# A change to a kernel

A Trainium2 kernel in raw Bass. Each change is traced through the code before it is run; then its result is given, and at the end why.

## The inputs

From the reference program:

~~~python
D_MODEL = 1024
BATCH = 1
SEQ = 1024
DEPTH = 1
ATTN_HEADS = 4
HEAD_DIM = 64
V_DIM = 2 * HEAD_DIM
ATTN_WIDTH = ATTN_HEADS * V_DIM
QK_WIDTH = ATTN_HEADS * 2 * HEAD_DIM
POOL_WINDOWS = (2, 4, 8, 16)
POOL_GROUPS = len(POOL_WINDOWS)
POOL_GROUP_DIM = 128
POOL_WIDTH = POOL_GROUPS * POOL_GROUP_DIM
N_BRANCHES = 2
GATE_WIDTH = N_BRANCHES * D_MODEL
IN_COLS = 2 * QK_WIDTH + ATTN_WIDTH + POOL_WIDTH + GATE_WIDTH
D_FF = 4 * D_MODEL
BLOCK_Q = 128
EPS = 1e-6
NEG_BIG = -1e30
kernel_name = "hybrid_diffattn_pool_gated_block"
_drawn_inputs = setup_inputs
def setup_inputs(seed: int = 0) -> dict:
    key = jax.random.key(seed)
    ks = jax.random.split(key, 20)
    f = jnp.float32
    nrm = lambda k, shape, s: jax.random.normal(k, shape, f) * s
    return {
        "x": jax.random.normal(ks[0], (BATCH, SEQ, D_MODEL), f),
        "norm1_g": 1.0 + nrm(ks[1], (DEPTH, D_MODEL), 0.1),
        "w_in": nrm(ks[2], (DEPTH, D_MODEL, IN_COLS), D_MODEL ** -0.5),
        "b_gate": nrm(ks[3], (DEPTH, GATE_WIDTH), 0.1),
        "q_norm_g": 1.0 + nrm(ks[4], (DEPTH, HEAD_DIM), 0.1),
        "k_norm_g": 1.0 + nrm(ks[5], (DEPTH, HEAD_DIM), 0.1),
        "lam_params": nrm(ks[6], (DEPTH, 4, HEAD_DIM), 0.1),
        "subln_g": 1.0 + nrm(ks[7], (DEPTH, V_DIM), 0.1),
        "pool_w": nrm(ks[8], (DEPTH, POOL_GROUPS, POOL_GROUP_DIM, POOL_GROUP_DIM), POOL_GROUP_DIM ** -0.5),
        "pool_scale": 1.0 + nrm(ks[9], (DEPTH, POOL_WIDTH), 0.1),
        "w_up_attn": nrm(ks[10], (DEPTH, ATTN_WIDTH, D_MODEL), ATTN_WIDTH ** -0.5),
        "w_up_pool": nrm(ks[11], (DEPTH, POOL_WIDTH, D_MODEL), POOL_WIDTH ** -0.5),
        "w_o": nrm(ks[12], (DEPTH, D_MODEL, D_MODEL), D_MODEL ** -0.5),
        "norm2_g": 1.0 + nrm(ks[13], (DEPTH, D_MODEL), 0.1),
        "w_mlp_in": nrm(ks[14], (DEPTH, D_MODEL, D_FF), D_MODEL ** -0.5),
        "w_mlp_out": nrm(ks[15], (DEPTH, D_FF, D_MODEL), D_FF ** -0.5),
    }
def setup_inputs(seed=0):
    import zlib
    import numpy as np
    out = dict(_drawn_inputs(seed))
    spreads = {}
    factors = {}
    for name, (base, spread) in spreads.items():
        noise = np.random.default_rng([zlib.crc32(name.encode()), seed]).standard_normal(out[name].shape)
        drawn = base * np.exp(spread * noise) if base else spread * noise
        out[name] = __import__('jax').numpy.asarray(drawn.astype(out[name].dtype))
    for name, factor in factors.items():
        out[name] = (out[name] * factor).astype(out[name].dtype)
    return out
~~~

## The kernel

This version passes the check below. Parts that the changes do not touch are left out, as marked.

~~~python
from contextlib import ExitStack
import concourse.bass as bass
from concourse import mybir
F32 = mybir.dt.float32
F32R = mybir.dt.float32r
ALU = mybir.AluOpType
ACT = mybir.ActivationFunctionType
AX = mybir.AxisListType
P = 128
KB = 1024
def trunk_layer(nc, x, norm1_g, w_in, b_gate, q_norm_g, k_norm_g, lam_params, subln_g,
                pool_w, pool_scale, w_up_attn, w_up_pool, w_o, norm2_g, w_mlp_in, w_mlp_out, y):
    _, SEQ, D = x.shape
    HEAD = q_norm_g.shape[1]
    VDIM = subln_g.shape[1]
    HEADS = w_up_attn.shape[1] // VDIM
    GROUPS = pool_w.shape[1]
# ... lines 18 to 22 left out
    T = SEQ // P
    KD = D // P
# ... lines 25 to 27 left out
    QK_COLS = HEADS * 2 * HEAD
    K0, V0 = QK_COLS, 2 * QK_COLS
    X0 = V0 + HEADS * VDIM
    G0 = X0 + GROUPS * P
    HALVES = (slice(0, HT), slice(HT, SEQ))
    ALL = slice(None)
    x_rows = x.rearrange("b (t p) d -> (b t) p d", p=P)
    y_rows = y.rearrange("b (t p) d -> (b t) p d", p=P)
    w_in_v = w_in.rearrange("l (k p) c -> (l p) k c", p=P)
# ... lines 37 to 42 left out
    with ExitStack() as ctx:
        BASE = 1152
        arena_used = []
        def at(name, kb, shape, dt=F32):
            off = BASE + int(kb * KB)
            size = 4
            for n in shape[1:]:
                size *= n
            arena_used.append(off + size)
            return nc.alloc_sbuf_tensor_at(name, shape, dt, offset=off)
        def both(name, kb, shape, apart):
            return (at(name + "_hi", kb, shape, F32R), at(name + "_lo", kb + apart, shape, F32R))
        featT = both("featT", 0, [P, KD, SEQ], 32)
        attnT = both("attnT", 64, [P, HEADS, SEQ], 16)
        h_row = [at(f"h_row{i}", 68 + 4 * i, [P, D]) for i in range(2)]
        g1_row = at("g1_row", 76, [P, D])
# ... lines 59 to 71 stand in the diff
        o_sum = [at(f"o_sum{i}", 212.5 + 0.5 * i, [P, P]) for i in range(2)]
        o_square = at("o_square", 213.5, [P, P])
        attn_norm = [at(f"attn_norm{i}", 214 + 0.5 * i, [P, P]) for i in range(2)]
        mixT = both("mixT", 96, [P, GROUPS, SEQ], 16)
# ... lines 76 to 81 left out
        LOW, HIGH = slice(0, HT), slice(HT, SEQ)
        GP = 2 * D // (2 * P)
        QG4 = KD // 2
        TOP, BOTTOM = slice(0, QG4), slice(QG4, KD)
# ... lines 86 to 134 left out
        o_raw = [[at(f"o_raw{i}_{j}", kb, [P, 4, HT]) for j, kb in enumerate(places)] for i, places in enumerate(O_PLACES)]
        o_lo = [[at(f"o_lo{i}_{j}", kb, [P, 4, HT], F32R) for j, kb in enumerate(places)] for i, places in enumerate(O_PLACES)]
        o11_lo = at("o11_lo", 184, [P, 4, HT], F32R)
        o22_lo = at("o22_lo", 208, [P, 4, HT], F32R)
        p7_acc = at("p7_acc", 208, [P, QN, HT])
# ... lines 140 to 145 stand in the diff
        BLOCK = 1024
        raw = [at(f"raw{i}", 192 + 4 * i, [P, BLOCK]) for i in range(4)]
        slot_hi = at("slot_hi", 160, [P, 4, BLOCK], F32R)
        slot_lo = at("slot_lo", 176, [P, 4, BLOCK], F32R)
        more_hi = at("more_hi", 64, [P, 4, BLOCK], F32R)
        more_lo = at("more_lo", 80, [P, 4, BLOCK], F32R)
        slots = [(slot_hi[:, i], slot_lo[:, i]) for i in range(4)]
        slots += [(more_hi[:, i], more_lo[:, i]) for i in range(4)]
        ident = at("ident", 216, [P, P])
        mask = at("mask", 217, [P, P])
        N_ROWS = 2 * D // P + GROUPS + 3
        vec_rows = at("vec_rows", 218, [N_ROWS, P])
# ... lines 158 to 164 left out
        neg_half, lam_sum, lam_exp, neg_lam, k_scale, sub_scale = sm(0, 4), sm(4, 2), sm(6, 2), sm(8), sm(9), sm(10)
# ... lines 166 to 178 left out
        bank = ctx.enter_context(nc.psum_tensor("bank", [P, 8, 512], F32))
        PROJ, TA, TB, OUT = 4, 5, 6, 7
        sems = {}
        def sem(name):
            sems[name] = ctx.enter_context(nc.semaphore(name))
            return sems[name]
        passed = sem("passed")
        raw_in = [sem(f"raw_in{i}") for i in range(4)]
        x_in = [sem(f"x_in{i}") for i in range(4)]
        res_in = [sem(f"res_in{i}") for i in range(3)]
        res_out = [sem(f"res_out{i}") for i in range(3)]
        pair_in = [sem(f"pair_in{i}") for i in range(2)]
        u_out = [sem(f"u_out{i}") for i in range(7)]
        acc_in = [sem(f"acc_in{i}") for i in range(2)]
# ... lines 193 to 202 stand in the diff
         ta_full, ta_hi, ta_free, tb_full, tb_hi, tb_free, score_full, max_ready, exp_ready, recip_ready,
         coef_ready, w_tok_ready, out_full, out_part, out_free, a_squared, a_mean, a_inv, a_scaled,
         a_normed) = (sem(n) for n in (
             "proj_full", "proj_free", "qk_squared", "qk_summed", "qk_mean", "qk_inv", "qk_normed", "v_hi",
             "v_ready", "ta_full", "ta_hi", "ta_free", "tb_full", "tb_hi", "tb_free", "score_full",
             "max_ready", "exp_ready", "recip_ready", "coef_ready", "w_tok_ready", "out_full", "out_part",
             "out_free", "a_squared", "a_mean", "a_inv", "a_scaled", "a_normed"))
        masked = sem("masked")
# ... lines 211 to 230 left out
        def wait(eng, s, value):
            if not isinstance(value, int) or value > 0:
                eng.wait_ge(s, value)
        def apart(eng):
            eng.sem_inc(passed, 1)
        def steps(h):
            return 4 if isinstance(h, int) and h == HEADS else T
        def lagged(h, s, lag):
            there = s < steps(h) and not (isinstance(h, int) and (s < lag if h == 0 else h == HEADS and s >= lag))
            return there, (s - lag) % T, T * h + s - lag, (h if s >= lag else h - 1)
# ... lines 241 to 253 stand in the diff
            return wide_window[g][g % 2] if g in POOL_GROUPS else window[g]
        def first_bank(p, i):
            return PROJ if p == 0 else 2 * ((p - 1) % 2) + i
# ... lines 257 to 283 left out
        def tile_left(r):
# ... lines 285 to 292 left out
                return (a_merged, 2 * (6 + d) + i + 1) if i < 2 else (mix_split, 4 + 2 * d + i - 1)
# ... lines 294 to 300 stand in the diff
            else:
                eng.wait_ge(late_in[p - 6], 16)
        def gate_raw_loaded(eng, p):
            eng.wait_ge(raw_in[0], 16 * (RAW_LOADS[0] + p + 1))
        def up_loaded(eng, u):
            eng.wait_ge(raw_in[u % 2], 16 * (RAW_LOADS[u % 2] + (GP, 1)[u % 2] + u // 2 + 1))
# ... lines 307 to 314 left out
        def k4(ap, n):
            return ap.rearrange("p (k c) -> p k c", k=n)
# ... lines 317 to 353 left out
            return (o11_lo, o22_lo if c == 0 else b[3], o_t3_lo, o_t2_lo, o_t4_lo, b[1], b[2])[i]
# ... lines 355 to 378 stand in the diff
            sp.dma_start(vec_rows[SG:SG + 1, :], subln_g).then_inc(vec_in, 16)
            for r, g in ((QG, q_norm_g), (KG, k_norm_g)):
                for c in range(2):
# ... lines 382 to 398 stand in the diff
                else:
                    sp.wait_ge(first_done, 4 if p == 6 else 8)
                sp.dma_start(late_raw[p - 4][:], gate_cols(2 * p, P)).then_inc(raw_in[2 * p - 7] if p < 6 else late_in[p - 6], 16)
# ... lines 402 to 615 left out
        @block.gpsimd
# ... lines 617 to 629 stand in the diff
                pool.tensor_scalar(ms, ss, 1.0 / n_mean, EPS, ALU.mult, ALU.add).then_inc(mean_sem, 1)
                pool.wait_ge(mean_sem, mean_n)
                pool.tensor_tensor(out, ms, neg_half[:, 0:n], ALU.pow).then_inc(inv_sem, 1)
            def x_inverse(t, squared, mean, inv):
                inverse_root(x_ss[:, t:t + 1], D, x_ms[:, t:t + 1], x_rstd[:, t:t + 1], 1, squared, t + 1, mean, t + 1, inv)
            def output_scale(t, u):
                wait(pool, a_normed, u - 1)
# ... lines 637 to 654 stand in the diff
                    now, into = (xpT[:, g, :] if i == 0 else wide_window[g][(i - 1) % 2]), wide_window[g][i % 2]
                    if i == 0:
                        pool.wait_ge(gate_done, MIXER0 - 1)
                        pool.wait_ge(proj_free, BANK_USES * HEADS)
                    else:
                        pool.wait_ge(wide_step, wide_steps[g] + 2 * i)
                    pool.tensor_copy(into[:, 0:sh], now[:, 0:sh]).then_inc(wide_step, 1)
# ... lines 662 to 684 stand in the diff
                head(h)
            head(HEADS)
# ... lines 687 to 702 left out
        def _(act):
            def split_hi(number, r, loads, slot, used=None, used_n=0, width=BLOCK):
                act.wait_ge(raw_in[r], 16 * loads)
                if used is not None:
                    wait(act, used, used_n)
                nc.scalar.activation(slot[0][:, 0:width], raw[r][:, 0:width], ACT.Copy).then_inc(w_hi, 1)
            def x_square(t):
                act.wait_ge(x_in[t % 4], 16 * (t // 4 + 1))
                wait(act, x_squared, t)
                nc.scalar.activation(square1[:], x_tile[t % 4][:], ACT.Square,
                                     accum_out=x_ss[:, t:t + 1]).then_inc(x_squared, 1)
            def x_hi(t):
                for b in range(2):
                    act.wait_ge(xT_full, 2 * t + b + 1)
                    nc.scalar.activation(featT[0][:, 4 * b:4 * b + 4, t * P:(t + 1) * P],
                                         k4(bank[:, x_bank(t, b), :], 4), ACT.Copy).then_inc(xT_hi, 1)
            def take_projection(h, s):
                there, t, u, _ = lagged(h, s, 0)
# ... lines 721 to 728 stand in the diff
                    act.wait_ge(proj_free, use_of(h, t))
                    wait(act, qk_summed, u)
# ... lines 731 to 740 stand in the diff
                                     accum_out=exp_sum[t % 2][:, c:c + 1]).then_inc(exp_ready, 1)
            def take_pool(use, g, i):
                act.wait_ge(proj_full, use)
                apart(act)
                nc.scalar.activation(xpT[:, bass.ds(g, 1), i * HT:(i + 1) * HT], bank[:, PROJ:PROJ + 1, :],
                                     ACT.Copy).then_inc(proj_free, 1)
            def take_attn(t, of, n):
                act.wait_ge(ta_full, n)
                apart(act)
                nc.scalar.activation(attnT[0][:, bass.ds(of, 1), t * P:(t + 1) * P], bank[:, TA:TA + 1, 0:P],
                                     ACT.Copy, scale=sub_scale).then_inc(ta_hi, 1)
            def head(h, middle=None, late=None, between=None):
                first = isinstance(h, int) and h == 0
# ... lines 754 to 764 stand in the diff
                        wait(act, a_mean, u)
                        wait(act, a_squared, u)
                        nc.scalar.activation(o_square[:], o_sum[t % 2][:], ACT.Square, scale=recip[t % 4][:, 0:1],
                                             accum_out=a_ss).then_inc(a_squared, 1)
                    soft, ts, us, _ = lagged(h, s, 2)
                    there, t, u, _ = lagged(h, s, 3)
# ... lines 771 to 809 left out
                    there, t, u, _ = lagged(h, s, 3)
                    if there:
                        act.wait_ge(out_full, u + 1)
                        wait(act, out_free, u)
                        nc.scalar.activation(o_part[:], bank[:, OUT, P:2 * P], ACT.Copy).then_inc(out_part, 1)
                    there, t, u, of = lagged(h, s, 4)
                    if there and not (last and t == T - 1):
                        take_attn(t, of, ta + 1)
                        ta = ta + 1
# ... lines 819 to 845 stand in the diff
            def keep_first(p):
                act.wait_ge(first_done, 2 * p + 1)
                if p == 3:
                    act.wait_ge(a_normed, T * HEADS)
                    act.wait_ge(out_free, T * HEADS)
                    act.wait_ge(a_squared, T * HEADS)
# ... lines 852 to 918 left out
            def late(s):
                if s == 2:
# ... lines 921 to 928 stand in the diff
# ... lines 929 to 1095 left out
        def _(dve):
            def split_lo(number, r, slot, width=BLOCK):
                dve.wait_ge(w_hi, number)
                nc.vector.tensor_tensor(slot[1][:, 0:width], raw[r][:, 0:width], slot[0][:, 0:width],
                                        ALU.subtract).then_inc(w_ready, 1)
            def x_norm(t):
                dve.wait_ge(x_inv, t + 1)
                if t == 0:
                    dve.wait_ge(g1_in, 16)
                wait(dve, xT_full, 2 * (t - 1))
                nc.vector.scalar_tensor_tensor(h_row[t % 2][:], x_tile[t % 4][:], x_rstd[:, t:t + 1], g1_row[:],
                                               ALU.mult, ALU.mult).then_inc(h_ready, 1)
            def x_lo(t):
                for b in range(2):
                    dve.wait_ge(xT_hi, 2 * t + b + 1)
                    dst = (slice(None), slice(4 * b, 4 * b + 4), slice(t * P, (t + 1) * P))
# ... lines 1112 to 1118 stand in the diff
                nc.vector.tensor_tensor(lam_prod[:], pairs[:, :, 0, :], pairs[:, :, 1, :], ALU.mult).then_inc(lam_step, 1)
                dve.wait_ge(lam_step, 1)
                nc.vector.tensor_reduce(lam_sum, lam_prod[:], AX.X, ALU.add).then_inc(lam_step, 1)
                dve.wait_ge(lam_exped, 1)
                nc.vector.tensor_tensor(lam_diff, lam_exp[:, 1:2], lam_exp[:, 0:1], ALU.subtract).then_inc(lam_step, 1)
                dve.wait_ge(lam_step, 3)
                nc.vector.tensor_scalar(neg_lam, lam_diff, -LAMBDA_INIT, None, ALU.add).then_inc(lam_step, 1)
                dve.wait_ge(lam_step, 4)
                dve.wait_ge(vec_full, 1)
                nc.vector.tensor_copy(col[:], bank[:, OUT, 0:N_ROWS]).then_inc(col_ready, 1)
                dve.wait_ge(col_ready, 1)
                nc.vector.scalar_tensor_tensor(k_scale, col[:, QG:QG + 1], float(HEAD) ** -0.5, col[:, KG:KG + 1],
                                               ALU.mult, ALU.mult).then_inc(col_ready, 1)
                nc.vector.tensor_scalar(sub_scale, col[:, SG:SG + 1], 1.0 - LAMBDA_INIT, None,
                                        ALU.mult).then_inc(col_ready, 1)
                dve.wait_ge(col_ready, 3)
            def normalise_qk(h, s):
                there, t, u, _ = lagged(h, s, 1)
# ... lines 1137 to 1142 left out
            def sum_squares(h, s):
                there, t, u, _ = lagged(h, s, 0)
# ... lines 1145 to 1147 left out
            def take_attn(t, of, n):
                dve.wait_ge(ta_hi, n)
                nc.vector.scalar_tensor_tensor(attnT[1][:, bass.ds(of, 1), t * P:(t + 1) * P],
                                               bank[:, TA:TA + 1, 0:P], sub_scale,
                                               attnT[0][:, bass.ds(of, 1), t * P:(t + 1) * P],
                                               ALU.mult, ALU.subtract).then_inc(ta_free, 1)
            def head(h, middle=None, between=None):
                first = isinstance(h, int) and h == 0
# ... lines 1156 to 1166 stand in the diff
                        normalise_qk(h, s)
# ... lines 1168 to 1177 left out
                    there, t, u, _ = lagged(h, s, 3)
# ... lines 1179 to 1186 left out
                    there, t, u, _ = lagged(h, s, 3)
                    if there and t >= 4:
                        dve.wait_ge(ta_hi, ta + 1)
# ... lines 1190 to 1197 stand in the diff
                        nc.vector.tensor_scalar(attn_norm[t % 2][:], o_sum[t % 2][:], a_scale[t % 2], None,
                                                ALU.mult).then_inc(a_normed, 1)
                    there, t, u, _ = lagged(h, s, 2)
# ... lines 1201 to 1212 left out
                    there, t, u, _ = lagged(h, s, 1)
# ... lines 1214 to 1222 left out
                    there, t, u, _ = lagged(h, s, 3)
                    if there:
                        dve.wait_ge(out_part, u + 1)
                        nc.vector.tensor_tensor(o_sum[t % 2][:], bank[:, OUT, 0:P], o_part[:], ALU.add).then_inc(out_free, 1)
                    there, t, u, of = lagged(h, s, 4)
                    if there and not (last and t == T - 1):
                        take_attn(t, of, ta + 1)
# ... lines 1230 to 1253 stand in the diff
            step = [0]
# ... lines 1255 to 1259 left out
            def sums(g):
                if g == 0:
                    dve.wait_ge(gate_done, MIXER0)
                src = xpT[:, g, :]
                for i in range(g + 1):
                    sh = 1 << i
                    dst = window[g] if i == g else window[2]
# ... lines 1267 to 1269 left out
                    src = dst
            def means(g):
                w = 2 << g
                src = window_of(g)
# ... lines 1274 to 1420 left out
            def merged_lo(k, half, nth):
                dve.wait_ge(m_hi, nth)
                nc.vector.tensor_tensor(featT[1][:, k, half], mergedT[:, k, half], featT[0][:, k, half],
                                        ALU.subtract).then_inc(m_split, 1)
            def middle(s):
                if s == 2:
# ... lines 1427 to 1432 stand in the diff
                if s == 2:
                    side_add(3)
            head(HEADS, middle, between)
# ... lines 1436 to 1776 left out
        def _(pe):
            def passes(out, pairs, start=True, stop=True):
                steps = [(a, b) for (ah, al), (bh, bl) in pairs for a, b in ((ah, bh), (al, bh), (ah, bl))]
                for i, (a, b) in enumerate(steps):
                    mm = nc.tensor.matmul(out, a, b, start=start and i == 0, stop=stop and i == len(steps) - 1)
                return mm
            def cut(pair, *idx):
                return (pair[0][idx], pair[1][idx])
            def wblock(i, n=8):
                return (k4(slots[i][0], n), k4(slots[i][1], n))
            def x_transpose(t):
# ... lines 1788 to 1817 stand in the diff
                    mm = passes(bank[:, PROJ, :], [(cut(w, ALL, k), cut(featT, ALL, k, HALVES[i]))],
                                start=k == 0, stop=k == KD - 1)
                if KD - 1 in ks:
                    mm.then_inc(proj_full, 1)
            def weights_transpose(t, c):
                n = min(t + 1, 4) if c == 0 else t - 3
                b = TB if c == 0 else TA
                for k in range(n):
                    mm = nc.tensor.transpose(bank[:, b, k * P:(k + 1) * P],
                                             w_tok[:, (4 * c + k) * P:(4 * c + k + 1) * P], ident[:])
                return mm
            def first_products(p, ks):
                w = wblock(p) if p < 4 else (late_hi[p - 4], late_lo[p - 4])
                for i in range(2):
# ... lines 1832 to 1848 left out
                    mm = passes(bank[:, first_bank(p, i), :], [(cut(w, ALL, k), cut(featT, ALL, k, LOW)) for k in mine],
                                start=begins, stop=ends)
                    if ends:
                        mm.then_inc(first_done, 1)
            def scores(h, s, tb):
                there, t, u, _ = lagged(h, s, 2)
                if not there:
# ... lines 1856 to 1863 stand in the diff
                    p1 = min(n, p0 + 512)
                    for i in range(3):
                        for c in range(2):
                            rows = slice(c * HEAD, (c + 1) * HEAD)
                            a = (qT[0], qT[1], qT[0])[i][rows, t * P:(t + 1) * P]
                            b = (kT[0], kT[0], kT[1])[i][rows, p0:p1]
                            mm = nc.tensor.matmul(bank[:, 2 * c + p0 // 512, 0:p1 - p0], a, b, start=i == 0,
                                                  stop=i == 2)
                            if i == 2 and p1 == n:
                                mm.then_inc(score_full, 1)
            def head(h):
                first = isinstance(h, int) and h == 0
# ... lines 1876 to 1882 stand in the diff
                            pool_project(h - 1, 1, ks)
# ... lines 1884 to 1888 left out
                    scores_first = projects and s in (1, POOL_STEP + 1)
# ... lines 1890 to 1897 stand in the diff
                    if there:
                        pe.wait_ge(w_tok_ready, u + 1)
                        wait(pe, tb_free, tb)
# ... lines 1901 to 1904 left out
                    if there and t >= 4:
                        wait(pe, ta_free, ta)
# ... lines 1907 to 1909 left out
# ... lines 1910 to 1921 stand in the diff
                        wait(pe, tb_free, tb)
                        nc.tensor.transpose(bank[:, TB, 0:P], qk_norm[t % 2][:, 0:P], ident[:])
# ... lines 1924 to 1932 stand in the diff
# ... lines 1933 to 1936 left out
                            wide = (bank[:, OUT, 0:2 * P], hi, v_tok[:, k, :, :].rearrange("p a b -> p (a b)"))
                            narrow = (bank[:, OUT, 0:P], lo, v_tok[:, k, 0, :])
                            for i, m in enumerate((wide, narrow) if k == 0 else (narrow, wide)):
                                mm = nc.tensor.matmul(*m, start=k == 0 and i == 0, stop=k == t and i == 1)
                        mm.then_inc(out_full, 1)
                    there, t, u, _ = lagged(h, s, 4)
                    if there:
                        pe.wait_ge(a_normed, u + 1)
                        wait(pe, ta_free, ta)
                        nc.tensor.transpose(bank[:, TA, 0:P], attn_norm[t % 2][:], ident[:]).then_inc(ta_full, 1)
                        ta = ta + 1
                    if s == POOL_STEP and projects:
# ... lines 1949 to 1956 stand in the diff
            SIDES = (cut(featT, ALL, TOP, HIGH), cut(featT, ALL, BOTTOM, HIGH), side2, side3, side4)
# ... lines 1958 to 2126 left out
~~~

## The check

Each version is built for the chip and then run in the instruction-level simulator with its race detector on. The run must end, and the outputs must be finite and agree with the reference within bounds. A version can fail by a data race, a semaphore race, a deadlock, NaN or inf, wrong values, a read of memory that it has not written, or a refusal by the build. The simulator fills memory that was never written with NaN and refuses most reads of bytes that still belong to an earlier tile. The race detector takes semaphore waits and drains, with what follows from them, as order. Queue order serves between TensorE's matmuls and transposes, except in the row-tile case below; on another engine it does not order a compute instruction's write after an earlier compute instruction's read, whatever the distance. It also counts as data races, when nothing orders them, two engines on one PSUM bank and 32-partition quadrant, reads included; two matmuls from different row tiles of one tiling mode into one bank and quadrant; and two Pool instructions in which different Q7 cores both read or both write the same 16 partitions, the cores being counted from each operand's start partition. A wait on an engine's compute instruction covers its earlier compute instructions. Most reads of SBUF or PSUM bytes last written under another tensor's name are refused, padding included.

## Change 1, to the kernel above

~~~diff
--- before.py
+++ after.py
@@ -59,13 +59,15 @@
         square1 = at("square1", 84, [P, D])
         qT = both("qT", 96, [P, SEQ], 4)
         kT = both("kT", 104, [P, SEQ], 4)
+        v_w = both("v_w", 96, [P, KD, HEADS * P], 16)
+        v_part = [at(f"v_part{i}", 144 + 4 * i, [P, HEADS, 2, P], F32R) for i in range(2)]
         v_tok = at("v_tok", 112, [P, T, 2, P], F32R)
         wT = [both(f"wT{c}", 120 + 4 * c, [P, 4, P], 2) for c in range(2)]
         xpT = at("xpT", 128, [P, GROUPS, SEQ])
         x_tile = [at(f"x_tile{i}", 128 + 4 * i, [P, D]) for i in range(4)]
         prob = [at(f"prob{c}", 144 + 4 * c, [P, SEQ]) for c in range(2)]
         w_tok = at("w_tok", 152, [P, SEQ])
-        qkv = [at(f"qkv{i}", kb, [P, 3 * P]) for i, kb in enumerate((156, 157.5, 221))]
+        qkv = [at(f"qkv{i}", kb, [P, 2 * P]) for i, kb in enumerate((156, 157.5, 221))]
         qk_norm = [at(f"qk_norm{i}", 208 + i, [P, 2 * P]) for i in range(2)]
         qk_square = at("qk_square", 210, [P, 4, HEAD])
         o_part = at("o_part", 212, [P, P])
@@ -140,6 +142,7 @@
         o_t3, o_t2, o_t4 = (at(f"o_t{n}", kb, [P, 4, HT]) for n, kb in ((3, 72), (2, 80), (4, 88)))
         o_t3_lo, o_t2_lo, o_t4_lo = (at(f"o_t{n}_lo", kb, [P, 4, HT], F32R) for n, kb in ((3, 72), (2, 80), (4, 88)))
         u_store = nc.dram_tensor("u_store", [7, PAIRS, P, HT], F32, kind="Internal").ap()
+        v_store = nc.dram_tensor("v_store", [HEADS, P, T, 2, P], F32, kind="Internal").ap()
         first_store = nc.dram_tensor("first_store", [GP, P, HT], F32, kind="Internal").ap()
         gate_store = nc.dram_tensor("gate_store", [2 * GP, P, SEQ], F32, kind="Internal").ap()
         res_store = nc.dram_tensor("res_store", [T, P, D], F32, kind="Internal").ap()
@@ -193,10 +196,10 @@
         s_in = [sem(f"s_in{i}") for i in range(3)]
         o_in = [[sem(f"o_in{i}_{j}") for j in range(4)] for i in range(2)]
         vec_in, lam_sem, g1_in, g2_in, y_out = sem("vec_in"), sem("lam_sem"), sem("g1_in"), sem("g2_in"), sem("y_out")
-        zeroed, const_ready, ident_ready, mask_ready = (sem(n) for n in (
-            "zeroed", "const_ready", "ident_ready", "mask_ready"))
+        zeroed, const_ready = sem("zeroed"), sem("const_ready")
         vec_full, col_ready, lam_step, lam_exped = (sem(n) for n in ("vec_full", "col_ready", "lam_step", "lam_exped"))
         w_hi, w_ready = sem("w_hi"), sem("w_ready")
+        v_full, v_out, v_in = sem("v_full"), sem("v_out"), sem("v_in")
         x_squared, x_mean, x_inv, h_ready, xT_full, xT_hi, xT_split = (sem(n) for n in (
             "x_squared", "x_mean", "x_inv", "h_ready", "xT_full", "xT_hi", "xT_split"))
         (proj_full, proj_free, qk_squared, qk_summed, qk_mean, qk_inv, qk_normed, v_hi, v_ready,
@@ -241,13 +244,15 @@
         def at_head(h, per_head, missing):
             return 0 if isinstance(h, int) and h == 0 else per_head * h - missing
         def x_bank(t, b):
-            return 2 * b + (t != 1)
+            return 2 * (t % 2) + b
+        def v_bank(t):
+            return PROJ + t % 2
+        def head_w(h, i):
+            return HEADS + 3 * h + 1 + i
         POOL_STEP = 5
         BANK_USES = T + 2
         def use_of(h, t):
             return BANK_USES * h + t + 1 + (t > POOL_STEP)
-        X_TILES = ((1, 2), (3,), (4,), (5,), (6,), (7,))
-        PIECES = (1, 1, 2)
         FIRST_W = 4 * HEADS + 1
         GROUP_ORDER = (0, 1, 3, 2)
         def window_of(g):
@@ -294,7 +299,7 @@
             return p_gated, r - 23
         POOL_ORDER = (1, 0)
         WO_PLACE = (2, 3, 2, 3, 2, 3, 0, 1)
-        RAW_LOADS = (HEADS + 1, HEADS + 1, PIECES[2] * (HEADS + 1), HEADS + 1)
+        RAW_LOADS = (HEADS + 2, HEADS + 2, 2, HEADS + 2)
         def late_loaded(eng, p):
             if p < 6:
                 eng.wait_ge(raw_in[2 * p - 7], 16 * (RAW_LOADS[2 * p - 7] + 1))
@@ -355,24 +360,40 @@
         block = ctx.enter_context(nc.Block())
         @block.sync
         def _(sp):
-            def load(r, src, number, parts=8, behind=4, pieces=1):
-                wait(sp, w_ready, number - behind)
-                if not isinstance(number, int):
+            def load_x(t):
+                wait(sp, h_ready, t - 3)
+                sp.dma_start(x_tile[t % 4][:], x_rows[t]).then_inc(x_in[t % 4], 16)
+            def load_v_w(i):
+                src = w_in_v[:, 2 * i:2 * i + 2, V0:V0 + HEADS * P]
+                sp.dma_start(k4(raw[i][:], 2), src).then_inc(raw_in[i], 16)
+            def load(r, src, left):
+                sp.wait_ge(w_ready, left)
+                if not isinstance(left, int):
                     apart(sp)
-                dst, n = k4(raw[r][:], parts), parts // pieces
-                for i in range(pieces):
-                    sp.dma_start(dst[:, n * i:n * i + n], src[:, n * i:n * i + n]).then_inc(raw_in[r], 16)
+                sp.dma_start(k4(raw[r][:], KD), src).then_inc(raw_in[r], 16)
             def load_head(h):
-                for i, c0 in enumerate((0, K0, V0)):
-                    load(i, w_in_v[:, :, bass.ds(c0 + h * P, P)], 4 * h + 1 + i, pieces=PIECES[i])
-                load(3, w_in_v[:, :, bass.ds(X0 + (GROUPS - 1 - h) * P, P)], 4 * h + 4)
-            sp.dma_start(x_tile[0][:], x_rows[0]).then_inc(x_in[0], 16)
-            for i, c0 in enumerate((0, K0, V0)):
-                load(i, w_in_v[:, :, c0:c0 + P], 1 + i, pieces=PIECES[i])
-                if i == 0:
-                    sp.dma_start(g1_row[:], norm1_g.to_broadcast([P, D])).then_inc(g1_in, 16)
-            sp.dma_start(x_tile[1][:], x_rows[1]).then_inc(x_in[1], 16)
-            sp.dma_start(x_tile[2][:], x_rows[2]).then_inc(x_in[2], 16)
+                first = isinstance(h, int)
+                for i, c0 in enumerate((0, K0)):
+                    load(i, w_in_v[:, :, bass.ds(c0 + h * P, P)], 1 + i if first else head_w(h, i) - 3)
+                load(3, w_in_v[:, :, bass.ds(X0 + (GROUPS - 1 - h) * P, P)], 4 if first else head_w(h, 2) - 3)
+            def load_v(h):
+                if isinstance(h, int):
+                    sp.wait_ge(v_full, T)
+                    sp.wait_ge(v_out, 16 * T)
+                    src = v_store[h:h + 1]
+                else:
+                    sp.wait_ge(out_full, T * h)
+                    apart(sp)
+                    src = v_store[bass.ds(h, 1)]
+                sp.dma_start(v_tok[:].bitcast(F32), src.rearrange("o p t a c -> (o p) t a c")).then_inc(v_in, 16)
+            load_x(0)
+            load_v_w(0)
+            sp.dma_start(g1_row[:], norm1_g.to_broadcast([P, D])).then_inc(g1_in, 16)
+            load_v_w(1)
+            load_x(1)
+            load_v_w(2)
+            load_v_w(3)
+            load_x(2)
             rows_of = lambda v: v.rearrange("l (j p) -> (l j) p", p=P)
             sp.dma_start(vec_rows[BG:PS, :], rows_of(b_gate)).then_inc(vec_in, 16)
             sp.dma_start(vec_rows[PS:SG, :], rows_of(pool_scale)).then_inc(vec_in, 16)
@@ -382,17 +403,26 @@
                     sp.dma_start(vec_rows[r:r + 1, c * HEAD:(c + 1) * HEAD], g).then_inc(vec_in, 16)
             sp.dma_start(lam_in[:].rearrange("p a b -> p (a b)"),
                          lam_params.rearrange("l a b -> l (a b)").to_broadcast([P, 4 * HEAD])).then_inc(lam_sem, 16)
-            sp.dma_start(x_tile[3][:], x_rows[3]).then_inc(x_in[3], 16)
-            for t in range(4, T):
-                sp.wait_ge(h_ready, t - 3)
-                sp.dma_start(x_tile[t % 4][:], x_rows[t]).then_inc(x_in[t % 4], 16)
-            load(3, w_in_v[:, :, X0 + (GROUPS - 1) * P:X0 + GROUPS * P], 4)
+            def store_v(t):
+                sp.wait_ge(v_ready, t + 1)
+                wait(sp, v_out, 16 * t)
+                sp.dma_start(v_store[:, :, t].rearrange("h p a c -> p h a c"), v_part[t % 2][:].bitcast(F32)).then_inc(v_out, 16)
+            load_x(3)
+            load_x(4)
+            load_x(5)
+            load_head(0)
+            for t in range(T):
+                if t + 6 < T:
+                    load_x(t + 6)
+                store_v(t)
+            load_v(0)
             with sp.Fori(1, HEADS) as h:
                 load_head(h)
+                load_v(h)
             def gate_cols(n, width):
                 return w_in_v[:, :, G0 + n * P:G0 + n * P + width]
             for p in range(4):
-                load(p, gate_cols(2 * p, P), FIRST_W + p, pieces=(*PIECES, 1)[p])
+                load(p, gate_cols(2 * p, P), (head_w(HEADS - 1, 0), head_w(HEADS - 1, 1), 3, head_w(HEADS - 1, 2))[p])
             def load_late(p):
                 if p < 6:
                     sp.wait_ge(w_ready, FIRST_W + (1 if p == 4 else 3))
@@ -617,13 +647,12 @@
         def _(pool):
             pool.memset(ident[:], 0.0).then_inc(zeroed, 1)
             pool.memset(mask[:], 0.0).then_inc(zeroed, 1)
-            pool.memset(neg_half, -0.5).then_inc(const_ready, 1)
-            pool.wait_ge(zeroed, 2)
+            pool.memset(neg_half, -0.5).then_inc(zeroed, 1)
+            pool.wait_ge(zeroed, 3)
             pool.affine_select(out=ident[:], in_=ident[:], compare_op=ALU.not_equal, fill=1.0, base=0,
-                               pattern=[[-1, P]], channel_multiplier=1).then_inc(ident_ready, 1)
+                               pattern=[[-1, P]], channel_multiplier=1).then_inc(const_ready, 1)
             pool.affine_select(out=mask[:], in_=mask[:], compare_op=ALU.is_ge, fill=NEG_BIG, base=0,
-                               pattern=[[-1, P]], channel_multiplier=1).then_inc(mask_ready, 1)
-            pool.wait_ge(const_ready, 1)
+                               pattern=[[-1, P]], channel_multiplier=1).then_inc(const_ready, 1)
             def inverse_root(ss, n_mean, ms, out, n, src, src_n, mean_sem, mean_n, inv_sem):
                 pool.wait_ge(src, src_n)
                 apart(pool)
@@ -637,18 +666,6 @@
                 inverse_root(a_ss, VDIM, a_ms, a_rstd, 1, a_squared, u + 1, a_mean, u + 1, a_inv)
                 pool.wait_ge(a_inv, u + 1)
                 pool.tensor_tensor(a_scale[t % 2], a_rstd, recip[t % 4][:, 0:1], ALU.mult).then_inc(a_scaled, 1)
-            def split_v(h, s):
-                there, t, u, of = lagged(h, s, 2)
-                if not there:
-                    return
-                if t == 0:
-                    wait(pool, out_full, T * of)
-                pool.wait_ge(proj_free, use_of(of, t))
-                apart(pool)
-                v = qkv[t % 3][:, 2 * P:3 * P]
-                pool.tensor_copy(v_tok[:, t, 0, :], v).then_inc(v_hi, 1)
-                pool.wait_ge(v_hi, u + 1)
-                pool.tensor_tensor(v_tok[:, t, 1, :], v, v_tok[:, t, 0, :], ALU.subtract).then_inc(v_ready, 1)
             def wide_sums(g, rounds):
                 for i in rounds:
                     sh = 1 << i
@@ -662,23 +679,15 @@
                     pool.tensor_tensor(into[:, sh:], now[:, sh:], now[:, 0:SEQ - sh], ALU.add).then_inc(wide_step, 1)
             def head(h):
                 for s in range(steps(h)):
-                    if isinstance(h, int) and h == 0 and s < len(X_TILES):
-                        for t in X_TILES[s]:
-                            if t + 2 < T:
-                                x_inverse(t + 2, x_squared, x_mean, x_inv)
                     there, t, u, _ = lagged(h, s, 4)
                     if there:
                         output_scale(t, u)
-                    if s < 2:
-                        split_v(h, s)
                     there, t, u, _ = lagged(h, s, 0)
                     if there:
                         wait(pool, qk_normed, u - 1)
                         inverse_root(qk_ss[t % 2], HEAD, qk_ms, qk_rstd[t % 2], 4,
                                      qk_summed, u + 1, qk_mean, u + 1, qk_inv)
-                    if s >= 2:
-                        split_v(h, s)
-            for t in range(3):
+            for t in range(T):
                 x_inverse(t, x_squared, x_mean, x_inv)
             head(0)
             with pool.Fori(1, HEADS) as h:
@@ -721,8 +730,7 @@
                 if there:
                     act.wait_ge(proj_full, use_of(h, t))
                     wait(act, qk_normed, u - 1 if t < 2 else u - 2)
-                    wait(act, v_ready, u - 1 if t < 2 else u - 2)
-                    nc.scalar.activation(qkv[t % 3][:], bank[:, PROJ, 0:3 * P], ACT.Copy).then_inc(proj_free, 1)
+                    nc.scalar.activation(qkv[t % 3][:], bank[:, PROJ, 0:2 * P], ACT.Copy).then_inc(proj_free, 1)
             def square_qk(h, s):
                 there, t, u, _ = lagged(h, s, 0)
                 if there:
@@ -731,10 +739,12 @@
                     nc.scalar.activation(qk_square[:].rearrange("p a b -> p (a b)"), qkv[t % 3][:, 0:2 * P],
                                          ACT.Square).then_inc(qk_squared, 1)
             def head_weights(h, i):
-                split_hi(4 * h + 5 + i, i, PIECES[i] * (h + 2), slots[i], proj_full, use_of(h, T - 1))
+                split_hi(head_w(h + 1, i), i, h + 3, slots[i], proj_full, use_of(h, T - 1))
             def exponential(c, t, u):
                 n = (t + 1) * P
                 act.wait_ge(max_ready, 2 * u + c + 1)
+                if isinstance(u, int) and u == 0:
+                    act.wait_ge(v_out, 16 * T)
                 wait(act, w_tok_ready, u)
                 nc.scalar.activation(prob[c][:, 0:n], bank[:, 2 * c:2 * c + 2, :].rearrange("p a b -> p (a b)")[:, 0:n],
                                      ACT.Exp, bias=neg_max[t % 2][:, c:c + 1],
@@ -754,11 +764,6 @@
                 last = steps(h) < T
                 ta, tb = at_head(h, 12, 7), at_head(h, 2 * T, 4)
                 for s in range(steps(h)):
-                    if first and s < len(X_TILES):
-                        for t in X_TILES[s]:
-                            if t + 2 < T:
-                                x_square(t + 2)
-                            x_hi(t)
                     there, t, u, _ = lagged(h, s, 4)
                     if there:
                         act.wait_ge(out_free, u + 1)
@@ -819,27 +824,44 @@
                     if s == 0 and not first:
                         take_projection(h, s)
                         square_qk(h, s)
-                    if first and s == 0:
-                        act.wait_ge(lam_step, 2)
-                        nc.scalar.activation(lam_exp, lam_sum, ACT.Exp).then_inc(lam_exped, 1)
                     if s == POOL_STEP and s < steps(h):
                         if first:
                             act.wait_ge(h_ready, T)
                         take_pool(BANK_USES * h + POOL_STEP + 2, GROUPS - 1 - h, 0)
                     if s == 2 and steps(h) == T:
-                        split_hi(4 * h + 4, 3, h + 1, slots[3], proj_full, BANK_USES * h)
+                        split_hi(head_w(h, 2), 3, h + 2, slots[3], proj_full, BANK_USES * h)
                     if s == T - 1:
-                        for i in range(3):
+                        for i in range(2):
                             head_weights(h, i)
                     if between:
                         between(s)
+            def v_w_hi(i):
+                act.wait_ge(raw_in[i], 16)
+                nc.scalar.activation(v_w[0][:, 2 * i:2 * i + 2, :], k4(raw[i][:], 2), ACT.Copy).then_inc(w_hi, 1)
+            def v_hi_part(t):
+                act.wait_ge(v_full, t + 1)
+                wait(act, v_out, 16 * (t - 1))
+                nc.scalar.activation(v_part[t % 2][:, :, 0, :], k4(bank[:, v_bank(t), :], HEADS), ACT.Copy).then_inc(v_hi, 1)
             x_square(0)
-            for i in range(3):
-                split_hi(1 + i, i, PIECES[i], slots[i])
-                if i == 1:
-                    x_hi(0)
+            v_w_hi(0)
+            v_w_hi(1)
+            x_hi(0)
+            v_w_hi(2)
+            v_w_hi(3)
             x_square(1)
             x_square(2)
+            for t in range(T):
+                if t + 1 < T:
+                    x_hi(t + 1)
+                if t + 3 < T:
+                    x_square(t + 3)
+                v_hi_part(t)
+                if t == 4:
+                    act.wait_ge(lam_step, 2)
+                    nc.scalar.activation(lam_exp, lam_sum, ACT.Exp).then_inc(lam_exped, 1)
+                if t == 5:
+                    split_hi(head_w(0, 0), 0, 2, slots[0])
+                    split_hi(head_w(0, 1), 1, 2, slots[1])
             head(0)
             with act.Fori(1, HEADS) as h:
                 head(h)
@@ -921,8 +943,10 @@
                     c11_sigmoid(0)
                     keep_first(1)
             def between(s):
+                if s == 0:
+                    split_hi(FIRST_W + 2, 2, 2, slots[2])
                 if s == 1:
-                    split_hi(FIRST_W + 3, 3, HEADS + 1, slots[3], proj_full, BANK_USES * HEADS)
+                    split_hi(FIRST_W + 3, 3, HEADS + 2, slots[3], proj_full, BANK_USES * HEADS)
             head(HEADS, middle, late, between)
             late_weights(4)
             keep_first(2)
@@ -1112,7 +1136,7 @@
                     nc.vector.tensor_tensor(featT[1][dst], k4(bank[:, x_bank(t, b), :], 4), featT[0][dst],
                                             ALU.subtract).then_inc(xT_split, 1)
             def head_weights(h, i):
-                split_lo(4 * h + 5 + i, i, slots[i])
+                split_lo(head_w(h + 1, i), i, slots[i])
             def vectors():
                 dve.wait_ge(lam_sem, 16)
                 pairs = lam_in[:].rearrange("p (a b) c -> p a b c", b=2)
@@ -1156,11 +1180,6 @@
                 last = steps(h) < T
                 ta, tb_parts = at_head(h, 12, 7), at_head(h, 3 * T, 5)
                 for s in range(steps(h)):
-                    if first and s < len(X_TILES):
-                        for t in X_TILES[s]:
-                            if t + 1 < T:
-                                x_norm(t + 1)
-                            x_lo(t)
                     there, t, u, _ = lagged(h, s, 2)
                     late_scores = there and t >= 3
                     if late_scores:
@@ -1190,8 +1209,6 @@
                         nc.vector.tensor_tensor(wT[1][1][:, 0:t - 3, :], k4(bank[:, TA, 0:(t - 3) * P], t - 3),
                                                 wT[1][0][:, 0:t - 3, :], ALU.subtract).then_inc(ta_free, 1)
                         ta = ta + 1
-                    if s == 0 and not first:
-                        head_weights(h - 1, 2)
                     there, t, u, _ = lagged(h, s, 4)
                     if there:
                         dve.wait_ge(a_scaled, u + 1)
@@ -1230,24 +1247,43 @@
                         ta = ta + 1
                     if s == 0 and not first:
                         sum_squares(h, s)
-                    if first and s == 0:
-                        vectors()
                     if s == 2 and steps(h) == T:
-                        split_lo(4 * h + 4, 3, slots[3])
+                        split_lo(head_w(h, 2), 3, slots[3])
                     if s == T - 1:
                         head_weights(h, 0)
                         head_weights(h, 1)
                     if between:
                         between(s)
-            dve.wait_ge(mask_ready, 1)
+            dve.wait_ge(const_ready, 2)
             for i in range(16):
                 nc.vector.memset(count_inv[:, i:i + 1], 1.0 / (i + 1))
+            def v_w_lo(i):
+                dve.wait_ge(w_hi, i + 1)
+                cut = (slice(None), slice(2 * i, 2 * i + 2))
+                nc.vector.tensor_tensor(v_w[1][cut], k4(raw[i][:], 2), v_w[0][cut], ALU.subtract).then_inc(w_ready, 1)
+            def v_lo_part(t):
+                dve.wait_ge(v_hi, t + 1)
+                part = v_part[t % 2]
+                nc.vector.tensor_tensor(part[:, :, 1, :], k4(bank[:, v_bank(t), :], HEADS), part[:, :, 0, :],
+                                        ALU.subtract).then_inc(v_ready, 1)
             x_norm(0)
-            for i in range(3):
-                split_lo(1 + i, i, slots[i])
-                if i == 1:
-                    x_lo(0)
+            v_w_lo(0)
+            v_w_lo(1)
+            x_lo(0)
             x_norm(1)
+            v_w_lo(2)
+            v_w_lo(3)
+            for t in range(T):
+                if t + 1 < T:
+                    x_lo(t + 1)
+                if t + 2 < T:
+                    x_norm(t + 2)
+                v_lo_part(t)
+                if t == 4:
+                    vectors()
+                if t == 5:
+                    split_lo(head_w(0, 0), 0, slots[0])
+                    split_lo(head_w(0, 1), 1, slots[1])
             head(0)
             with dve.Fori(1, HEADS) as h:
                 head(h)
@@ -1427,6 +1463,8 @@
                     c11_add(0)
                     side_add(2)
             def between(s):
+                if s == 0:
+                    split_lo(FIRST_W + 2, 2, slots[2])
                 if s == 1:
                     split_lo(FIRST_W + 3, 3, slots[3])
                     side_add(1)
@@ -1788,30 +1826,30 @@
                 pe.wait_ge(h_ready, t + 1)
                 for b in range(2):
                     if t > 1:
-                        pe.wait_ge(xT_split, 2 * (t - 1 if t > 2 else 0) + b + 1)
+                        pe.wait_ge(xT_split, 2 * (t - 2) + b + 1)
                     for k in range(4):
                         kk = 4 * b + k
                         mm = nc.tensor.transpose(bank[:, x_bank(t, b), k * P:(k + 1) * P],
                                                  h_row[t % 2][:, kk * P:(kk + 1) * P], ident[:])
                     mm.then_inc(xT_full, 1)
             def project(h, t, ks):
-                first = isinstance(h, int)
                 if 0 in ks:
                     if t == 0:
-                        pe.wait_ge(w_ready, 4 * h + 3)
-                    if first:
-                        pe.wait_ge(xT_split, 2 * t + 2)
-                    wait(pe, proj_free, use_of(h, t) - 1)
-                out = bank[:, PROJ, 0:3 * P].rearrange("p (m c) -> p m c", m=3)
+                        pe.wait_ge(w_ready, head_w(h, 1))
+                    if isinstance(h, int) and t == 0:
+                        pe.wait_ge(v_ready, T - 1)
+                    else:
+                        wait(pe, proj_free, use_of(h, t) - 1)
+                out = k4(bank[:, PROJ, 0:2 * P], 2)
                 for k in ks:
                     a = cut(featT, ALL, k, slice(t * P, (t + 1) * P))
-                    b = (slot_hi[:, 0:3, k * P:(k + 1) * P], slot_lo[:, 0:3, k * P:(k + 1) * P])
+                    b = (slot_hi[:, 0:2, k * P:(k + 1) * P], slot_lo[:, 0:2, k * P:(k + 1) * P])
                     mm = passes(out, [(a, b)], start=k == 0, stop=k == KD - 1)
                 if KD - 1 in ks:
                     mm.then_inc(proj_full, 1)
             def pool_project(h, i, ks):
                 if 0 in ks:
-                    pe.wait_ge(w_ready, 4 * h + 4)
+                    pe.wait_ge(w_ready, head_w(h, 2))
                     pe.wait_ge(proj_free, BANK_USES * h + (POOL_STEP + 1 if i == 0 else BANK_USES - 1))
                 w = wblock(3)
                 for k in ks:
@@ -1856,8 +1894,6 @@
                     return
                 n = (t + 1) * P
                 pe.wait_ge(tb_free, tb)
-                if isinstance(h, int) and h == 0 and t == 4:
-                    pe.wait_ge(xT_split, 2 * T)
                 for c in range(2):
                     wait(pe, exp_ready, 2 * (u - 1) + c + 1)
                 for p0 in range(0, n, 512):
@@ -1876,7 +1912,6 @@
                 last = steps(h) < T
                 ta, tb = at_head(h, 12, 7), at_head(h, 2 * T, 4)
                 for s in range(steps(h)):
-                    x_tiles = X_TILES[s] if first and s < len(X_TILES) else ()
                     projects = lagged(h, s, 0)[0]
                     def part(ks):
                         if s == 0 and not first:
@@ -1890,8 +1925,6 @@
                     if scores_first:
                         scores(h, s, tb)
                     part(range(second))
-                    for t in x_tiles if s else x_tiles[:1]:
-                        x_transpose(t)
                     if not scores_first:
                         scores(h, s, tb)
                     there, t, u, _ = lagged(h, s, 3)
@@ -1910,12 +1943,6 @@
                     part(range(third, 8))
                     if last and s == steps(h) - 1:
                         first_products(3, range(KD))
-                    if first and s == 0:
-                        for t in x_tiles[1:]:
-                            x_transpose(t)
-                        pe.wait_ge(vec_in, 16 * 7)
-                        nc.tensor.transpose(bank[:, OUT, 0:N_ROWS], vec_rows[:],
-                                            ident[0:N_ROWS, 0:N_ROWS]).then_inc(vec_full, 1)
                     there, t, u, _ = lagged(h, s, 1)
                     if there:
                         pe.wait_ge(qk_normed, u + 1)
@@ -1924,9 +1951,10 @@
                         nc.tensor.transpose(bank[:, TB, P:2 * P], qk_norm[t % 2][:, P:2 * P],
                                             ident[:]).then_inc(tb_full, 1)
                         tb = tb + 1
-                    there, t, u, _ = lagged(h, s, 3)
+                    there, t, u, of = lagged(h, s, 3)
                     if there:
-                        pe.wait_ge(v_ready, u + 1)
+                        if t == 0:
+                            pe.wait_ge(v_in, 16 * of + 16)
                         wait(pe, out_free, u)
                         for k in range(t + 1):
                             if k == 0:
@@ -1949,8 +1977,25 @@
                         pool_project(h, 0, range(8))
                     if s == 0 and not first and projects:
                         project(h, 0, range(8))
-            pe.wait_ge(ident_ready, 1)
+            pe.wait_ge(const_ready, 1)
+            def v_project(t):
+                pe.wait_ge(xT_split, 2 * t + 2)
+                wait(pe, v_ready, t - 1)
+                for k in range(KD):
+                    if t == 0 and k % 2 == 0:
+                        pe.wait_ge(w_ready, k // 2 + 1)
+                    mm = passes(bank[:, v_bank(t), :], [(cut(featT, ALL, k, slice(t * P, (t + 1) * P)), cut(v_w, ALL, k))],
+                                start=k == 0, stop=k == KD - 1)
+                mm.then_inc(v_full, 1)
             x_transpose(0)
+            for t in range(T):
+                if t + 1 < T:
+                    x_transpose(t + 1)
+                v_project(t)
+                if t == 2:
+                    pe.wait_ge(vec_in, 16 * 7)
+                    nc.tensor.transpose(bank[:, OUT, 0:N_ROWS], vec_rows[:],
+                                        ident[0:N_ROWS, 0:N_ROWS]).then_inc(vec_full, 1)
             head(0)
             with pe.Fori(1, HEADS) as h:
                 head(h)
~~~

### Trace

1. Hunks in order.
- Buffers: `v_w` (96 and 112 KB, 16 KB each), `v_part0/1` (144 and 148 KB, 4 KB each); `qkv` shrinks to `[P, 2*P]`.
- DRAM `v_store`.
- Semaphores: `ident_ready` and `mask_ready` fold into `const_ready`; new `v_full`, `v_out`, `v_in`.
- Helpers `x_bank`, `v_bank`, `head_w`; `X_TILES` and `PIECES` go; `RAW_LOADS` changes.
- SP: `load_x`, `load_v_w`, `load`, `load_v`, `store_v`, new load order, gate-load waits.
- Pool: constant setup; `split_v` removed; all `x_inverse` moved before `head(0)`.
- ACT and DVE: `v_ready` wait dropped, V split prologue, slot 2 split moved to `between(0)`.
- PE: `x_transpose` waits, `project` over two slots, `v_project`, `v_in` wait, vector transpose moved.

2. Space. `v_w` hi is 8*512*4 = 16 KB at 96..112, lo is 112..128. These cover `qT` (96..104), `kT` (104..112), `v_tok` (112..120) and `wT` (120..128). `x_tile` starts at 128. `v_part` is 4*2*128*4 = 4 KB each, exactly `prob[0]` and `prob[1]`. Nothing extends the arena. The overlaps need ordering, taken in steps 8 and 9.

3. Constants. Pool raises `zeroed` three times and waits for 3, so `neg_half` and both memsets have landed before the selects. PE waits `const_ready` 1, DVE 2. Could the mask's increment satisfy PE's wait first? Both increments come from Pool in queue order, ident first, and a wait on an engine's compute instruction covers its earlier compute instructions. The value 1 stands for ident. Closed.

4. Weight numbering. `w_hi`/`w_ready`: V blocks 1..4. `head_w(0,0)=5`, `head_w(0,1)=6`, `head_w(0,2)=7`; head 1 has 8, 9, 10; head 3 has 14, 15, 16; `head_w(4,0)=17=FIRST_W`, `head_w(4,1)=18`, then 19 and 20 in `between(0)` and `between(1)`. ACT and DVE issue them in that order: 5 and 6 at prologue t=5, `head_w(h,2)` at s=2, the next pair at s=7.
Loads: `raw_in[0]` counts V as 1, head h as h+2, the gate as 6. `head_weights(h,i)` waits for h+3 loads; for h=3 that is 6 = `RAW_LOADS[0]`. `raw_in[3]` at s=2 waits h+2. `raw_in[2]` has V and one gate, and the split waits 2. Every count matches.
Reuse of `raw`: head 0 waits `w_ready` 1, 2, 4; head h waits `head_w(h,i)-3`, which is head h-1's number; gate loads wait 14, 15, 3, 16. Each is the last reader of that buffer, and `w_ready` follows `w_hi`, so ACT's read is included.

5. Prologue progress. SP issues x 0..2, the four V weight blocks, and the vectors. `load_x(4)` waits `h_ready` 1, `load_x(5)` waits 2, `load_head(0)` waits `w_ready` up to 4.
DVE's `x_norm(1)` needs ACT's `x_square(1)`, which follows `x_hi(0)` and `v_w_hi(3)`. Those need only PE's `x_transpose(0)` and loads already issued. PE's `x_transpose(1)` then passes, and `v_project(0)` waits `w_ready` 1..4 and `xT_split` 2, all reached before DVE enters its loop.
Trip t=0: SP loads x 6 after `h_ready` 3, which DVE's `x_norm(2)` gives before `v_lo_part(0)`. Trip 1: SP loads x 7 after store 0; ACT needs x 7 only at t=4. Could the V stores throttle ACT into a cycle? `v_hi_part(2)` waits `v_out` 16, store 0, which needs `v_ready` 1, already given.
At t=4 ACT waits `lam_step` 2 and DVE waits `lam_exped` 1; DVE gives two steps first, so they meet. PE's `vec_in` 112 at t=2 counts seven loads issued earlier. Last trip: `v_project(7)` waits `xT_split` 16 and `v_ready` 6. No cycle.

6. x banks. `x_bank` gives 0,1 for even t and 2,3 for odd. `x_transpose(2)` waits `xT_split` 1 and 2, the DVE reads of banks 0 and 1 of tile 0; t=7 waits 11 and 12, tile 5. ACT's reads precede via `xT_hi`. `h_row[t%2]` is rewritten after `xT_full` 2(t-1), tile t-2 transposed. `x_tile` slot t%4 is refilled after `h_ready` t-3. All close.

7. V banks. `v_bank` is 4 or 5, that is PROJ or TA. `v_project(t)` waits `v_ready` t-1, so tile t-2's DVE read is over, and ACT's read before it. Does `project(0,0)` collide in bank 4? Its last V user is t=6, and `pe.wait_ge(v_ready, T - 1)` is 7, tiles 0..6. Does TA collide with tile 7? The first TA write is the lag-4 transpose at s=4, after `a_normed` 1, a DVE instruction queued after `v_lo_part(7)`. Bank OUT: the DVE copy of `col` is at t=4, before `v_lo_part(6)`, so the same `v_ready` 7 wait orders it. The removed `xT_split` waits for scores and projections are covered by `v_project(7)`'s wait on 16 in PE order.

8. `v_w` reuse. `qT`, `kT` and `wT` take data PE transposed into banks after `v_project(7)`; the `tb_full` increments lie later on PE, so a wait on them covers those reads. The evacuation lines are left out. `v_tok` is filled by `load_v(0)` after `v_full` 8 and `v_out` 128; the DVE writes of lo reach PE by `w_ready` and then SP by `v_full`. Closed.

9. `v_part`. ACT rewrites slot t%2 after `v_out` 16(t-1), store t-2 complete. SP issues store t only after `v_out` 16t, so stores do not mix their partial increments, the hazard the Trainium skill's DMA page warns of. `prob` overwrites it in `exponential`: u=0 in head 0 is an int and waits `v_out` 16*T. Closed.

10. `v_store` round trip. The store maps bank columns h*128.. to `[h, p, t, a, c]`; the load reads one head in `p t a c` order, matching `v_tok`. Both sides are `bitcast(F32)`, so there is no cast; the DMA page reserves casts for GpSimd, and these are plain sync-queue copies. Bits of the hi and lo halves are kept. Does a matmul on DMA-filled F32R bytes break a build rule? The Trainium skill does not say; the values were rounded when ACT and DVE wrote them.

11. `v_tok` per head. `load_v(h)` waits `out_full` 8h, reached in head h at s=2 (t=7 of head h-1); PE needs it at s=3, where `v_in` 16h+16 is waited at t=0. In between SP blocks only on that, and the next head's weights are needed at s=7. `load_v(h+1)` comes after PE passed the previous `v_in` wait, so increments are ordered.

12. Removed Pool work. `split_v` was the reader of the third part of `qkv`; its waits on `proj_free`, `out_full`, `v_hi` served that part. `take_projection` now reads 256 columns matching `project`'s `k4(bank[:, PROJ, 0:2 * P], 2)` over slots 0 and 1. `qk_normed` still guards `qkv[t%3]`. `output_scale` and `inverse_root` have their own waits.

13. Slot 2 at the end. Number 19 is split in `between(0)`, before 20 in `between(1)`; no earlier reader of slot 2 exists now. The lines choosing when PE first uses block 2 are left out; the number and its producing step on DVE, s=0 of `head(HEADS)`, are as before.

14. Weighing. No fault was met. The riskiest access is the DMA into `v_tok` over `v_w` lo, closed by `sp.wait_ge(v_full, T)`; next is `prob` over `v_part`, closed by `act.wait_ge(v_out, 16 * T)`. What remains is unseen lines and the DMA-filled F32R operand. The forecast is a pass.

Verdict before the run: it passes the check (chance of passing: 80 in 100).

### Result

The version passed the check. It also gave the right result on a Trainium2 chip.

## Why change 1 passed

A near version failed with a semaphore race:

~~~text
SemaphoreRace: Activation (I-1478) waits for semaphore $151 v_out >= 16, which can be met by SP (I-303) (incremented it to 16) and also by SP (I-307) (incremented it to 32): on hardware the wait may pass after either.
~~~

From that version to this one:

~~~diff
--- before.py
+++ after.py
@@ -406,4 +406,5 @@
             def store_v(t):
                 sp.wait_ge(v_ready, t + 1)
+                wait(sp, v_out, 16 * t)
                 sp.dma_start(v_store[:, :, t].rearrange("h p a c -> p h a c"), v_part[t % 2][:].bitcast(F32)).then_inc(v_out, 16)
             load_x(3)
~~~

The riskiest place is the reuse of the two `v_part` slots. ACT rewrites slot `t % 2` after `wait(act, v_out, 16 * (t - 1))`, so tile 2 waits for 16, which must mean that store 0 has landed. All eight stores raise the one semaphore `v_out`. Queue order on SP does not make store 0 finish before store 1, so the wait is sound only if each later store's increment is ordered after the wait or after the increments that the wait counts.

`wait(sp, v_out, 16 * t)` in `store_v` gives this: store 1 is not issued until `v_out` is 16, store 2 not until 32, and so on.

The near version lacks that line. Its `store_v(1)` needs only `v_ready` 2, and store 0 may still be running. The message names that case: ACT's wait for `v_out >= 16` can be met by SP's I-303 or by I-307; these are likely stores 0 and 1. The rule is in the message, and the Trainium skill's DMA page backs it: with two DMAs in flight on one semaphore, the later one's partial increments can fill the count. ACT could then overwrite a slot that is still being read. The full version also gave the right result on a chip.

The trace in hindsight. Step 9 decided it: it names the one-store-at-a-time wait and the partial increments of the DMA page. Step 14 does not list that risk: it gives the riskiest access as the DMA into `v_tok`, and next `prob` over `v_part`.

Step 5 says store 0 "needs `v_ready` 1, already given", which is right, and its "No cycle" holds, though it does not list the new SP wait `16 * t`. Step 11's "reached in head h at s=2" is right: tile 7 at lag 3 falls there.

Step 8 rested on evacuation lines left out, step 13 on the unseen first use of block 2. The pass settles step 10's doubt about the F32R load, in the build and on the chip.

To carry over. When several DMAs raise one semaphore and a consumer waits for an intermediate count, check that each DMA which the wait does not count is ordered after that wait, or after the full increments of the DMAs which it counts.
